# A change to a kernel

A Trainium2 kernel in raw Bass. Each change is traced through the code before it is run; then its result is given, and at the end why.

## The inputs

From the reference program:

~~~python
D_MODEL = 1024
BATCH = 1
SEQ = 1024
DEPTH = 2
RMS_EPS = 1e-5
CONV_WIDTH = 4
MLSTM_HEADS = 4
MLSTM_DH = D_MODEL // (2 * MLSTM_HEADS)
MLSTM_W = MLSTM_HEADS * MLSTM_DH
MLSTM_CHUNK = 64
DIFF_HEADS = 4
DIFF_DH = D_MODEL // (4 * DIFF_HEADS)
DIFF_DV = 2 * DIFF_DH
DIFF_QK_W = DIFF_HEADS * DIFF_DH
DIFF_W = DIFF_HEADS * DIFF_DV
Q_BLOCK = 128
AB_SPLITS = (2 * MLSTM_W, MLSTM_W, MLSTM_W, MLSTM_HEADS, MLSTM_HEADS,
             2 * DIFF_QK_W, 2 * DIFF_QK_W, DIFF_W)
AB_IN = sum(AB_SPLITS)
AB_OUT_IN = MLSTM_W + DIFF_W
SSM_INNER = 2 * D_MODEL
SSM_HEADDIM = 64
SSM_HEADS = SSM_INNER // SSM_HEADDIM
SSM_STATE = 128
SSM_GROUPS = 8
SSM_HPG = SSM_HEADS // SSM_GROUPS
SSM_CONV_CH = SSM_INNER + 2 * SSM_GROUPS * SSM_STATE
SSM_IN = SSM_INNER + SSM_CONV_CH + SSM_HEADS
SSM_CHUNK = 64
D_FF = 4 * D_MODEL
kernel_name = "hybrid_mlstm_diffattn_mamba2"
~~~

The reference program's inputs, by name, type and shape:

~~~text
x: float32 [1, 1024, 1024]
norm_mix_g: float32 [2, 1024]
norm_mlp_g: float32 [2, 1024]
ab_w_in: float32 [1, 1024, 3592]
ab_conv_w: float32 [1, 4, 1024]
ab_conv_b: float32 [1, 1024]
ab_i_bias: float32 [1, 4]
ab_f_bias: float32 [1, 4]
ab_mnorm_g: float32 [1, 512]
ab_lam_q1: float32 [1, 64]
ab_lam_k1: float32 [1, 64]
ab_lam_q2: float32 [1, 64]
ab_lam_k2: float32 [1, 64]
ab_dnorm_g: float32 [1, 512]
ab_w_out: float32 [1, 1024, 1024]
ssm_w_in: float32 [1, 1024, 6176]
ssm_conv_w: float32 [1, 4, 4096]
ssm_conv_b: float32 [1, 4096]
ssm_dt_bias: float32 [1, 32]
ssm_a_log: float32 [1, 32]
ssm_d: float32 [1, 32]
ssm_norm_g: float32 [1, 2048]
ssm_w_out: float32 [1, 2048, 1024]
mlp_w1: float32 [2, 1024, 4096]
mlp_w2: float32 [2, 4096, 1024]
final_g: float32 [1024]
~~~

## The kernel

This version passes the check below. Parts that the changes do not touch are left out, as marked.

~~~python
from contextlib import ExitStack, contextmanager
import numpy as np
import concourse.bass as bass
from concourse import mybir
F32 = mybir.dt.float32
F32R = mybir.dt.float32r
ALU = mybir.AluOpType
ACT = mybir.ActivationFunctionType
AX = mybir.AxisListType
P = 128
HALF = 512
D = 1024
T = 1024
KD = D // P
NC = T // P
# ... lines 16 to 37 left out
class Tally:
# ... lines 39 to 41 left out
    def next(self, sem, by=1):
        key = sem.name
        self.rel[key] = self.rel.get(key, 0) + by
        value = self.base.get(key, 0) + self.rel[key]
        if self.i is not None:
            value = self.i * self.per[key] + value
        return value
    def skip(self, sem, by=1):
        self.rel[sem.name] = self.rel.get(sem.name, 0) + by
    def loop(self, n, body):
        engine, base = self.e, self.base
        for key, v in self.rel.items():
            base[key] = base.get(key, 0) + v
        self.rel, self.e = {}, Silent()
        body(0)
        self.per, self.rel, self.e = self.rel, {}, engine
        with engine.Fori(0, n) as i:
            self.i = i
            body(i)
        for key, v in self.per.items():
            base[key] = base.get(key, 0) + n * v
        self.rel, self.per, self.i = {}, None, None
def trunk(nc, x, norm_mix_g, norm_mlp_g, ab_w_in, ab_conv_w, ab_conv_b, ab_i_bias, ab_f_bias,
# ... lines 65 to 67 left out
    with ExitStack() as ctx:
# ... lines 69 to 72 left out
        X = sb("X", [P, KD, T])
        HH = sb("HH", [P, KD, T], F32R)
        HL = sb("HL", [P, KD, T], F32R)
# ... lines 76 to 81 left out
        gains = sb("gains", [P, 4, KD])
# ... lines 83 to 100 left out
        y_hi, y_lo = z_hi[:, 0:2, :], z_hi[:, 2:4, :]
        gate_hi, gate_lo = (z_hi[:, m, 0:KD * 36].rearrange("p (k n) -> p k n", k=KD) for m in range(2))
# ... lines 103 to 120 left out
        pair = [ctx.enter_context(nc.psum_tensor(f"pair{k}", [P, 2, HALF], F32)) for k in range(4)]
        w_loaded = [sem(f"w_loaded{s}") for s in range(2)]
        w_split = [sem(f"w_split{s}") for s in range(2)]
        unit_done = [sem(f"unit_done{s}") for s in range(2)]
        part_done = [sem(f"part_done{s}") for s in range(4)]
        pair_free = [sem(f"pair_free{s}") for s in range(4)]
        dve_done, act_done, pool_done = (sem(f"{n}_done") for n in ("dve", "act", "pool"))
# ... lines 128 to 130 left out
        turned_done = [sem(f"turned_done{s}") for s in range(2)]
        x_read = [sem(f"x_read{s}") for s in range(2)]
# ... lines 133 to 212 left out
        v_turned = sem("v_turned")
        values_ready = sem("values_ready")
        vd_ready = sem("vd_ready")
        vd_turned = sem("vd_turned")
# ... lines 217 to 225 left out
        y_ready = sem("y_ready")
# ... lines 227 to 236 left out
        def load_unit(t, slot, dst, src):
            t.e.wait_ge(w_split[slot], t.next(w_split[slot]))
            t.e.sem_inc(begun, 1)
            t.e.dma_start(dst, src).then_inc(w_loaded[slot], 16)
        def split_unit(t, slot):
            t.e.wait_ge(w_loaded[slot], t.next(w_loaded[slot], 16))
            t.e.wait_ge(unit_done[slot], t.next(unit_done[slot]))
# ... lines 244 to 246 left out
            t.e.tensor_tensor(w_lo[:, slot, :], w_raw[:, slot, :], w_hi[:, slot, :].bitcast(F32),
                              ALU.subtract).then_inc(w_split[slot], 1)
        def products(t, ps, m, slot, col, rhs_hi, rhs_lo, first, last):
            for w, r in ((w_hi, rhs_hi), (w_hi, rhs_lo), (w_lo, rhs_hi)):
                for n in range(2):
                    ins = t.e.matmul(ps[0:m, n, :], w[:, slot, col:col + m], r[:, n * HALF:(n + 1) * HALF],
                                     start=first and w is w_hi and r is rhs_hi,
                                     stop=last and w is w_lo)
            return ins
        def project(t, slot, ks=range(KD), fresh=False):
            if 0 in ks:
                t.e.wait_ge(w_split[slot], t.next(w_split[slot]))
                t.e.wait_ge(pair_free[slot], t.next(pair_free[slot]))
            for k in ks:
                if fresh:
                    t.e.wait_ge(low_ready, t.next(low_ready))
                ins = products(t, pair[slot], P, slot, k * P, HH[:, k, :], HL[:, k, :], k == 0, k == KD - 1)
            if KD - 1 in ks:
                ins.then_inc(unit_done[slot], 1)
# ... lines 266 to 268 left out
        def sp_x(t):
            def body(i):
                for b in range(2):
                    t.e.wait_ge(x_read[b], t.next(x_read[b]))
                    t.e.dma_start(x_in[:, b, :], x[0, bass.ds(i * 2 * P + b * P, P), :]).then_inc(x_loaded[b], 16)
            t.loop(NC // 2, body)
        def pe_x(t):
            t.e.wait_ge(const_ready, t.next(const_ready))
            def body(i):
                for b in range(2):
                    t.e.wait_ge(x_loaded[b], t.next(x_loaded[b], 16))
                    t.e.wait_ge(pair_free[b], t.next(pair_free[b]))
                    for k in range(KD):
                        ins = t.e.transpose(pair[b][:, k // 4, k % 4 * P:(k % 4 + 1) * P],
                                            x_in[:, b, k * P:(k + 1) * P], ident[:, :])
                    ins.then_inc(turned_done[b], 1)
# ... lines 285 to 298 stand in the diff
            for k in range(KD):
                t.e.wait_ge(x_tile_ready, t.next(x_tile_ready))
                t.e.activation(HH[:, k, :], X[:, k, :], ACT.Copy,
                               scale=gains[:, which, k:k + 1]).then_inc(high_ready, 1)
                t.e.wait_ge(sq_used, t.next(sq_used))
                t.e.activation(squares[:, k % 2, :], X[:, k, :], ACT.Square).then_inc(sq_ready, 1)
            t.e.wait_ge(norm_sum, t.next(norm_sum))
            t.e.activation(R[:, :], flat(pair[3]), ACT.Ln, scale=1.0 / D, bias=eps_col[:, 0:1]).then_inc(act_done, 1)
            t.e.wait_ge(act_done, t.next(act_done))
            t.e.sem_inc(pair_free[3], 1)
            t.e.activation(R[:, :], R[:, :], ACT.Exp, scale=power).then_inc(r_ready, 1)
        def norm_tile(t, which, k):
            t.e.wait_ge(high_ready, t.next(high_ready))
            t.e.scalar_tensor_tensor(out=HL[:, k, :], in0=X[:, k, :], scalar=gains[:, which, k:k + 1],
# ... lines 313 to 322 left out
            if k == KD - 1:
                t.e.sem_inc(sum_ready, 1)
        def add_tile(t, k, p, norm):
            if norm is None:
                t.e.tensor_tensor(X[:, k, :], X[:, k, :], flat(pair[p]), ALU.add).then_inc(pair_free[p], 1)
            else:
                t.e.tensor_tensor(X[:, k, :], X[:, k, :], flat(pair[p]), ALU.add).then_inc(dve_done, 1)
                t.e.wait_ge(dve_done, t.next(dve_done))
                t.e.sem_inc(pair_free[p], 1)
                t.e.sem_inc(x_tile_ready, 1)
                if k > 0:
                    norm_tile(t, norm, k - 1)
                if k == KD - 1:
                    norm_tile(t, norm, k)
        def pe_first_unit(t):
            project(t, 0, fresh=True)
            t.e.wait_ge(sum_ready, t.next(sum_ready))
            t.e.wait_ge(pair_free[3], t.next(pair_free[3]))
            for n in range(2):
                ins = t.e.matmul(pair[3][:, n, :], ones[:, :], square_sum[:, n * HALF:(n + 1) * HALF],
# ... lines 343 to 345 left out
        def sp_mlp(t, l):
            w1 = mlp_w1[l].rearrange("(k p) n -> p k n", p=P)
            w2 = mlp_w2[l].rearrange("(k p) n -> p k n", p=P)
            def body(i):
                for j in range(4):
                    load_unit(t, j % 2, w_raw[:, j % 2, :].rearrange("p (k n) -> p k n", k=KD),
                              w1[:, :, bass.ds(i * FB + j * P, P)])
                for j in range(4):
                    load_unit(t, j % 2, w_raw[:, j % 2, :].rearrange("p (k n) -> p k n", k=4),
                              w2[:, bass.ds(i * 4, 4), j * 2 * P:(j + 1) * 2 * P])
            t.loop(N_FB, body)
        def pool_units(t, n, slots):
            def body(i):
                for s in slots:
                    split_unit(t, s)
            t.loop(n, body)
# ... lines 362 to 365 left out
        def pe_mlp(t):
            def body(i, first):
                for j in range(1 if first else 0, 4):
                    project(t, j % 2)
                for j in range(4):
                    t.e.wait_ge(w_split[j % 2], t.next(w_split[j % 2]))
                    for m, k in Z_IN_TURN if j else Z_LATE:
                        p = mlp_pair(j, m)
                        if k == 0:
                            t.e.wait_ge(pair_free[p], t.next(pair_free[p]))
                        if j == 0 and m == 0:
                            t.e.wait_ge(z_low, t.next(z_low))
                        ins = products(t, pair[p], P, j % 2, k * 2 * P + m * P, z_hi[:, k, :],
                                       z_lo[:, k, :], k == 0, k == 3)
                        if k == 3:
                            ins.then_inc(unit_done[j % 2] if m else part_done[p], 1)
            body(0, True)
            t.loop(N_FB - 1, lambda i: body(i, False))
        def dve_mlp(t, norm):
            t.e.wait_ge(r_ready, t.next(r_ready))
            def body(i, norm):
                for j in range(4):
                    t.e.wait_ge(unit_done[j % 2], t.next(unit_done[j % 2]))
                    t.e.scalar_tensor_tensor(out=z[:, j % 2, :], in0=flat(pair[j % 2]), scalar=0.0, in1=R[:, :],
                                             op0=ALU.max, op1=ALU.mult).then_inc(dve_done, 1)
                    t.e.wait_ge(dve_done, t.next(dve_done))
                    t.e.sem_inc(z_ready, 1)
                    t.e.sem_inc(pair_free[j % 2], 1)
                    t.e.wait_ge(z_high, t.next(z_high))
                    t.e.tensor_tensor(z_lo[:, j, :], z[:, j % 2, :], z_hi[:, j, :].bitcast(F32),
                                      ALU.subtract).then_inc(z_low, 1)
                for j in range(4):
                    for m in range(2):
                        p = mlp_pair(j, m)
                        if m:
                            t.e.wait_ge(unit_done[j % 2], t.next(unit_done[j % 2]))
                        else:
                            t.e.wait_ge(part_done[p], t.next(part_done[p]))
                        add_tile(t, 2 * j + m, p, norm)
            t.loop(N_FB - 1, lambda i: body(i, None))
            body(N_FB - 1, norm)
        def act_mlp(t):
            def body(i):
                for j in range(4):
                    t.e.wait_ge(z_ready, t.next(z_ready))
                    t.e.activation(z[:, j % 2, :], z[:, j % 2, :], ACT.Square).then_inc(act_done, 1)
                    t.e.wait_ge(act_done, t.next(act_done))
                    t.e.activation(z_hi[:, j, :], z[:, j % 2, :], ACT.Copy).then_inc(z_high, 1)
            t.loop(N_FB, body)
# ... lines 415 to 420 left out
        qd, kd, vd = cut(1), cut(2), cut(3).rearrange("p (c e) -> p c e", c=NC)
# ... lines 422 to 425 left out
        o_t = cut(6)
        conv_y, conv_th = cut(7), cut(8)
        mq, mk = cut(9), cut(10)
        v_tok = cut(4).rearrange("p (c e) -> p c e", c=NC)
        kw_tok = cut(12).rearrange("p (c e) -> p c e", c=NC)
        c_all = conv_th.rearrange("p (c e) -> p c e", c=NC)
        h_tok = conv_y.rearrange("p (c e) -> p c e", c=NC)
        o_gate = mk
        hm_t = mq
        gate_raw = cut(13)[:, 0:KD * 36].rearrange("p (k n) -> p k n", k=KD)
        lam_rows = cut(12)[:, 0:4 * AD].rearrange("p (a n) -> p a n", a=4)
        def pair_chunks(p):
            return pair[p][:, :, :].rearrange("p a (c n) -> p (a c) n", n=P)
# ... lines 439 to 465 left out
        def pe_gates(t):
# ... lines 467 to 469 left out
            for k in range(KD):
                for w, r in ((gate_hi, HH), (gate_hi, HL), (gate_lo, HH)):
                    for n in range(2):
                        ins = t.e.matmul(pair[2][0:M, n, :], w[:, k, :], r[:, k, n * HALF:(n + 1) * HALF],
                                         start=(k == 0 and w is gate_hi and r is HH),
                                         stop=(k == KD - 1 and w is gate_lo))
# ... lines 476 to 567 left out
        def act_gates(t):
# ... lines 569 to 572 left out
            t.e.activation(rows_e[f, :], rows_f[f, :], ACT.Abs).then_inc(act_done, 1)
            t.e.wait_ge(act_done, t.next(act_done))
# ... lines 575 to 581 left out
            t.e.activation(row_w[h, :], row_w[h, :], ACT.Exp).then_inc(act_done, 1)
            t.e.wait_ge(act_done, t.next(act_done))
# ... lines 584 to 600 left out
        def halves(qb):
            return (width(qb) + HALF - 1) // HALF
        def pe_scores(t, qb, m):
            t.e.wait_ge(pair_free[2], t.next(pair_free[2]))
            part = slice(m * AD, (m + 1) * AD)
            for n in range(halves(qb)):
                w = min(HALF, width(qb) - n * HALF)
                ins = t.e.matmul(pair[2][:, n, 0:w], qd[part, qb * P:(qb + 1) * P],
                                 kd[part, n * HALF:n * HALF + w], start=True, stop=True)
# ... lines 610 to 620 left out
        def pe_values(t, qb):
            t.e.wait_ge(probs_t_ready, t.next(probs_t_ready))
            for kb in range(qb + 1):
                ins = t.e.matmul(pair[3][:, 1, 0:P], vd[:, kb, :], prob_t[:, kb * P:(kb + 1) * P],
# ... lines 625 to 654 left out
        def act_turned(t, qb, n):
            w = min(HALF, width(qb) - n * HALF)
            t.e.wait_ge(probs_turned, t.next(probs_turned))
            t.e.activation(prob_t[:, n * HALF:n * HALF + w], pair[3][:, 0, 0:w], ACT.Copy).then_inc(probs_t_ready, 1)
        def act_values(t, qb):
            t.e.wait_ge(values_ready, t.next(values_ready))
            t.e.activation(o_t[:, qb * P:(qb + 1) * P], pair[3][:, 1, 0:P], ACT.Copy).then_inc(act_done, 1)
            t.e.wait_ge(act_done, t.next(act_done))
            t.e.sem_inc(pair_free[3], 1)
        def turn(t, p, src):
            t.e.wait_ge(pair_free[p], t.next(pair_free[p]))
            for c in range(NC):
                ins = t.e.transpose(turned(p, c), src(c), ident[:, :])
            return ins
        def scaled(t, out, s, by=1.0):
            t.e.wait_ge(unit_done[s], t.next(unit_done[s]))
# ... lines 671 to 694 left out
        def dve_conv(t, out, y, th, s, w, m, beside=nothing, late=nothing):
            dve_conv_begin(t, s)
            beside()
# ... lines 698 to 709 left out
        def sp_projections(t, i, units):
            w = ab_w_in[0].rearrange("(k p) n -> p k n", p=P)
            for j, c in enumerate(units):
                load_unit(t, j % 2, w_raw[:, j % 2, :].rearrange("p (k n) -> p k n", k=KD),
                          w[:, :, bass.ds(i * P + c, P)])
        def pe_attend(t, beside):
            for qb in range(NC + 1):
                if qb < NC:
                    pe_scores(t, qb, 0)
                if qb >= 1:
                    pe_turn_probs(t, qb - 1, 0)
# ... lines 721 to 726 stand in the diff
                if qb < NC and beside:
# ... lines 728 to 733 stand in the diff
                ins = t.e.matmul(pair[2][:, n, :], ones[:, :], prob[0][0][:, n * HALF:(n + 1) * HALF],
                                 start=True, stop=True)
            ins.then_inc(o_sum, 1)
        def dve_unit(t, j, i):
            if j < 2:
                dve_conv(t, (mq, mk)[j], conv_y, conv_th, j % 2, conv_w, bass.ds(i + j * MH, 1))
                t.e.sem_inc(mqk_ready, 1)
            elif j == 2:
                scaled(t, conv_y, 0)
                t.e.sem_inc(mv_ready, 1)
# ... lines 744 to 746 left out
        def act_unit(t, j, i):
            if j < 2:
                act_conv(t, conv_y, conv_th, conv_w, conv_b, bass.ds(i + j * MH, 1))
        def dve_attend(t, i, beside):
            for qb in range(NC):
                unit = qb // 2 - 1
                col = bass.ds(i + 1 + unit * MH, 1)
                dve_scores(t, qb, 0)
                if beside and qb in (2, 4):
                    dve_conv_begin(t, unit)
                if beside and qb in (3, 5):
                    dve_conv_taps(t, conv_y, conv_w, col, (2,))
                if beside and qb == 6:
# ... lines 760 to 765 stand in the diff
                    dve_conv_silu(t, (mq, mk)[unit], conv_y, conv_th)
                    t.e.sem_inc(mqk_ready, 1)
            if beside:
                dve_unit(t, 3, i + 1)
            for _ in range(2 * halves(NC - 1)):
                t.e.wait_ge(probs_turned, t.next(probs_turned))
            t.e.tensor_scalar(bias_dist, bias_dist, SLOPE, None, ALU.mult).then_inc(dve_done, 1)
            t.e.wait_ge(dve_done, t.next(dve_done))
            t.e.sem_inc(gates_free, 1)
            t.e.wait_ge(o_rstd, t.next(o_rstd))
            t.e.tensor_tensor(o_t, o_t, prob[0][1], ALU.mult).then_inc(o_normed, 1)
            t.e.wait_ge(y_high, t.next(y_high))
            t.e.scalar_tensor_tensor(out=y_lo[:, 1, :], in0=o_t, scalar=dnorm[:, bass.ds(i, 1)],
                                     in1=y_hi[:, 1, :].bitcast(F32), op0=ALU.mult,
                                     op1=ALU.subtract).then_inc(y_ready, 1)
        def act_attend(t, i, beside):
            for qb in range(NC + 1):
# ... lines 783 to 786 left out
                if beside and qb in (2, 4):
                    act_conv_tap(t, conv_y, conv_w, conv_b, bass.ds(i + 1 + (qb // 2 - 1) * MH, 1))
                if beside and qb in (3, 5):
                    act_conv_tanh(t, conv_y, conv_th)
# ... lines 791 to 796 left out
            t.e.activation(prob[0][0], o_t, ACT.Square).then_inc(o_squared, 1)
            t.e.wait_ge(o_sum, t.next(o_sum))
            t.e.activation(prob[0][1], flat(pair[2]), ACT.Ln, scale=1.0 / DH, bias=eps_col[:, 0:1]).then_inc(act_done, 1)
            t.e.wait_ge(act_done, t.next(act_done))
# ... lines 801 to 803 left out
            t.e.activation(y_hi[:, 1, :], o_t, ACT.Copy, scale=dnorm[:, bass.ds(i, 1)]).then_inc(y_high, 1)
# ... lines 805 to 808 left out
            t.e.dma_start(inter, ab_rows[1, bass.ds(i, 1), :].to_broadcast([P, T])).then_inc(gates_here, 16)
        def sp_out(t, i):
            wo = ab_w_out[0].rearrange("(a r) n -> r a n", a=2)
            for j in range(2):
                load_unit(t, j, w_raw[:, j, :].rearrange("p (a n) -> p a n", a=2),
                          wo[bass.ds(i * P, P), :, j * HALF:(j + 1) * HALF])
        def pe_out(t, j):
            t.e.wait_ge(w_split[j], t.next(w_split[j]))
            for m in range(4):
                p = 2 + m % 2
                t.e.wait_ge(pair_free[p], t.next(pair_free[p]))
# ... lines 820 to 825 stand in the diff
                if m == 3:
                    t.e.wait_ge(unit_done[j], t.next(unit_done[j]))
                else:
                    t.e.wait_ge(part_done[p], t.next(part_done[p]))
                add_tile(t, 4 * j + m, p, norm)
# ... lines 831 to 838 stand in the diff
            for c in range(NC):
                ins = t.e.matmul(turned(3, c), mk[:, c * P:(c + 1) * P], mq[:, c * P:(c + 1) * P],
                                 start=True, stop=True)
            ins.then_inc(qk_done, 1)
            t.e.wait_ge(kw_ready, t.next(kw_ready))
            t.e.wait_ge(v_tok_ready, t.next(v_tok_ready))
            t.e.wait_ge(pair_free[2], t.next(pair_free[2]))
            for c in range(NC - 1):
                t.e.matmul(turned(2, c), kw_tok[:, c, :], v_tok[:, c, :], start=True, stop=True)
                ins = t.e.matmul(pair[2][:, 1, 3 * P + c:3 * P + c + 1], kw_tok[:, c, :], ones[:, 0:1],
                                 start=True, stop=True)
            ins.then_inc(state_parts, 1)
            project(t, 1)
            if out:
                t.e.wait_ge(y_ready, t.next(y_ready, 2))
                pe_out(t, 0)
# ... lines 855 to 858 left out
            for c in range(NC):
                w = gate_w[:, c * P:(c + 1) * P]
                q = mq[:, c * P:(c + 1) * P]
                t.e.matmul(turned(3, c), w, v_tok[:, c, :], start=True, stop=(c == 0))
                if c > 0:
                    t.e.matmul(turned(3, c), q, c_all[:, c, :], start=False, stop=True)
                ins = t.e.matmul(pair[2][:, 0, c:c + 1], w, ones[:, 0:1], start=True, stop=(c == 0))
                if c > 0:
                    ins = t.e.matmul(pair[2][:, 0, c:c + 1], q, n_all[:, c:c + 1], start=False, stop=True)
            ins.then_inc(num_ready, 1)
            if out:
                pe_out(t, 1)
            project(t, 0)
# ... lines 872 to 878 stand in the diff
            t.e.tensor_tensor(chunks(gate_w), chunks(gate_w), g_col.to_broadcast([P, NC, P]), ALU.add).then_inc(dve_done, 1)
            t.e.wait_ge(dve_done, t.next(dve_done))
            t.e.scalar_tensor_tensor(out=chunks(gate_w), in0=chunks(gate_w), scalar=0.0,
                                     in1=causal[:, :, :].to_broadcast([P, NC, P]), op0=ALU.min,
                                     op1=ALU.add).then_inc(decay_ready, 1)
            t.e.wait_ge(k_turned, t.next(k_turned))
            t.e.tensor_tensor(kw_tok, pair_chunks(3), gate_cols[:, 1, :, bass.ds(i, 1)].to_broadcast([P, NC, P]),
                              ALU.mult).then_inc(dve_done, 1)
            t.e.wait_ge(dve_done, t.next(dve_done))
            t.e.sem_inc(pair_free[3], 1)
# ... lines 889 to 930 left out
            t.e.tensor_tensor(h_tok, pair_chunks(3),
# ... lines 932 to 939 left out
            t.e.tensor_reduce(den[:, 2, :], kw_tok, AX.X, ALU.add).then_inc(h_squared, 1)
# ... lines 941 to 945 left out
            scaled(t, o_t, 0)
# ... lines 947 to 949 left out
            t.e.scalar_tensor_tensor(out=hm_t, in0=o_gate, scalar=1.0, in1=flat(pair[3]), op0=ALU.add,
                                     op1=ALU.mult).then_inc(dve_done, 1)
            t.e.wait_ge(dve_done, t.next(dve_done))
            t.e.sem_inc(pair_free[3], 1)
            t.e.sem_inc(hm_ready, 1)
            t.e.wait_ge(y_high, t.next(y_high))
            t.e.scalar_tensor_tensor(out=y_lo[:, 0, :], in0=hm_t, scalar=mnorm[:, bass.ds(i, 1)],
                                     in1=y_hi[:, 0, :].bitcast(F32), op0=ALU.mult,
                                     op1=ALU.subtract).then_inc(y_ready, 1)
        def act_mlstm(t, i):
# ... lines 960 to 968 stand in the diff
            t.e.wait_ge(k_turned, t.next(k_turned))
            t.e.activation(o_gate, conv_in[:, 3:3 + T], ACT.Tanh, scale=0.5).then_inc(mo_tanh, 1)
            t.e.wait_ge(h_squared, t.next(h_squared))
            t.e.activation(den[:, 3, :], den[:, 2, :], ACT.Ln, scale=1.0 / DH, bias=eps_col[:, 0:1]).then_inc(act_done, 1)
            t.e.wait_ge(act_done, t.next(act_done))
            t.e.activation(den[:, 3, :], den[:, 3, :], ACT.Exp, scale=-0.5).then_inc(h_rstd, 1)
# ... lines 975 to 983 stand in the diff
            t.e.wait_ge(rows_made, t.next(rows_made, 2))
            t.e.dma_start(ab_rows[0], neg_g[0:MH, :]).then_inc(rows_kept, 16)
            t.e.dma_start(ab_rows[1], inter_row[0:MH, :]).then_inc(rows_kept, 16)
            t.e.wait_ge(rows_kept, t.next(rows_kept, 32))
            sp_gate_rows(t, 0)
            w = ab_w_in[0].rearrange("(k p) n -> p k n", p=P)
            for s, c in ((1, C_DK), (0, C_DV)):
                load_unit(t, s, w_raw[:, s, :].rearrange("p (k n) -> p k n", k=KD), w[:, :, c:c + P])
            def body(i):
                sp_projections(t, i + 1, U_MLSTM)
                w = ab_w_in[0].rearrange("(k p) n -> p k n", p=P)
                for j, c in enumerate((C_DQ, C_DK)):
                    load_unit(t, j, w_raw[:, j, :].rearrange("p (k n) -> p k n", k=KD), w[:, :, bass.ds((i + 1) * P + c, P)])
                    if j == 0:
                        sp_gate_rows(t, i + 1)
                sp_out(t, i)
                load_unit(t, 0, w_raw[:, 0, :].rearrange("p (k n) -> p k n", k=KD), w[:, :, bass.ds((i + 1) * P + C_DV, P)])
            t.loop(MH - 1, body)
# ... lines 1002 to 1007 left out
                split_unit(t, s)
        def pe_ab(t):
            for j in range(1, 5):
                project(t, j % 2)
            pe_gate_cols(t)
            pe_mlstm(t, False)
            def body(i):
                t.e.wait_ge(qk_ready, t.next(qk_ready))
                pe_attend(t, True)
                pe_mlstm(t, True)
# ... lines 1018 to 1026 stand in the diff
            def body(i):
                dve_attend(t, i, True)
# ... lines 1029 to 1034 stand in the diff
            act_mlstm(t, 0)
            def body(i):
                act_attend(t, i, True)
                act_mlstm(t, i + 1)
            t.loop(MH - 1, body)
            act_attend(t, MH - 1, False)
        C_Z, C_X, C_B, C_C = 0, INNER, 2 * INNER, 2 * INNER + G * NS
        C_DT = C_C + G * NS
        M_B, M_C = INNER // P, INNER // P + G
        c_t, b_t = cut(0), cut(1)
        x_t = [cut(2), cut(3)]
# ... lines 1046 to 1057 left out
        dt_raw = cut(9)[:, 0:KD * SH].rearrange("p (k n) -> p k n", k=KD)
        def sp_ssm_small(t):
            w = ssm_w_in[0].rearrange("(k p) n -> p k n", p=P)
            col = dict(allow_slow_non_contiguous=True)
            t.skip(resid_ready, max(ssm_at - 1, 0))
# ... lines 1063 to 1074 left out
        def pe_steps(t):
            t.e.wait_ge(gate_split, t.next(gate_split))
            t.e.wait_ge(pair_free[2], t.next(pair_free[2]))
            for k in range(KD):
                for w, r in ((gate_hi, HH), (gate_hi, HL), (gate_lo, HH)):
                    for n in range(2):
                        ins = t.e.matmul(pair[2][0:SH, n, :], w[:, k, 0:SH], r[:, k, n * HALF:(n + 1) * HALF],
                                         start=(k == 0 and w is gate_hi and r is HH),
                                         stop=(k == KD - 1 and w is gate_lo))
            ins.then_inc(gates_done, 1)
        def pe_step_cols(t):
            t.e.wait_ge(rows_turn, t.next(rows_turn))
            t.e.wait_ge(pair_free[3], t.next(pair_free[3]))
            for q, row in enumerate((dt_row, a_row, wa_row)):
                for c in range(NC):
                    at = q * NC * SH + c * SH
                    ins = t.e.transpose(pair[3][:, at // HALF, at % HALF:at % HALF + SH], row[0:SH, c * P:(c + 1) * P],
# ... lines 1092 to 1151 left out
        def act_steps(t):
# ... lines 1153 to 1156 left out
            t.e.activation(u_row[h, :], dt_row[h, :], ACT.Abs).then_inc(act_done, 1)
            t.e.wait_ge(act_done, t.next(act_done))
            t.e.activation(u_row[h, :], u_row[h, :], ACT.Exp, scale=-1.0).then_inc(act_done, 1)
            t.e.wait_ge(act_done, t.next(act_done))
# ... lines 1161 to 1166 left out
            t.e.activation(wa_row[h, :], wa_row[h, :], ACT.Exp).then_inc(act_done, 1)
            t.e.wait_ge(act_done, t.next(act_done))
            t.e.sem_inc(rows_turn, 1)
            t.e.activation(ea_row[h, :], a_row[h, :], ACT.Exp).then_inc(act_done, 1)
            t.e.wait_ge(act_done, t.next(act_done))
            t.e.sem_inc(ea_ready, 1)
            t.e.sem_inc(srows_made, 1)
        def sp_ssm(t):
            w = ssm_w_in[0].rearrange("(k p) n -> p k n", p=P)
            wo = ssm_w_out[0].rearrange("(q a p) n -> q p a n", a=2, p=P)
            def unit(s, at):
                load_unit(t, s, w_raw[:, s, :].rearrange("p (k n) -> p k n", k=KD), w[:, :, at])
            def out_unit(i, j):
                load_unit(t, j, w_raw[:, j, :].rearrange("p (a n) -> p a n", a=2),
                          wo[bass.ds(i, 1), :, :, j * HALF:(j + 1) * HALF].rearrange("q p a n -> (q p) a n"))
# ... lines 1182 to 1225 left out
            t.loop(G - 2, lambda i: group(i + 1, True, True))
# ... lines 1227 to 1236 left out
        def pe_ssm_out(t, j):
            t.e.wait_ge(w_split[j], t.next(w_split[j]))
            for m, p in enumerate(OUT_PAIRS[j]):
                t.e.wait_ge(pair_free[p], t.next(pair_free[p]))
                for k in range(2):
                    ins = products(t, pair[p], P, j, k * HALF + m * P, y_hi[:, k, :], y_lo[:, k, :], k == 0, k == 1)
                ins.then_inc(unit_done[j] if m == 3 else part_done[p], 1)
        def dve_ssm_out(t, j, lo, hi, norm=None):
            for m in range(lo, hi):
                p = OUT_PAIRS[j][m]
                if m == 3:
                    t.e.wait_ge(unit_done[j], t.next(unit_done[j]))
                else:
                    t.e.wait_ge(part_done[p], t.next(part_done[p]))
                add_tile(t, 4 * j + m, p, norm)
        def pe_ssm(t):
# ... lines 1253 to 1268 left out
            def group(out, more):
                project(t, 0)
                project(t, 1)
                if not out:
                    pe_step_cols(t)
                t.e.wait_ge(bc_ready, t.next(bc_ready, 2))
                turn(t, 2, lambda c: b_t[:, c * P:(c + 1) * P]).then_inc(b_turned, 1)
                t.e.wait_ge(pair_free[3], t.next(pair_free[3]))
                for c in range(NC):
                    ins = t.e.matmul(turned(3, c), b_t[:, c * P:(c + 1) * P], c_t[:, c * P:(c + 1) * P],
                                     start=True, stop=True)
                ins.then_inc(cb_done, 1)
                t.e.wait_ge(x_ready, t.next(x_ready))
                turn(t, 2, lambda c: x_t[0][:, c * P:(c + 1) * P]).then_inc(x_turned, 1)
# ... lines 1283 to 1291 stand in the diff
                    t.e.wait_ge(pair_free[2 + m], t.next(pair_free[2 + m]))
                    for c in range(NC - 1):
# ... lines 1294 to 1300 stand in the diff
                y(1)
                if more:
                    project(t, 0)
                t.e.wait_ge(y_squares, t.next(y_squares))
                t.e.wait_ge(pair_free[2], t.next(pair_free[2]))
                for n in range(2):
                    ins = t.e.matmul(pair[2][:, n, :], ones[:, :], z_t[0][:, n * HALF:(n + 1) * HALF],
                                     start=True, stop=True)
                ins.then_inc(y_sum, 1)
                if more:
                    project(t, 1)
            project(t, 1)
            group(False, True)
            t.loop(G - 2, lambda i: group(True, True))
            group(True, False)
            t.e.wait_ge(y_ready, t.next(y_ready, 2))
            pe_ssm_out(t, 0)
            pe_ssm_out(t, 1)
        def dve_ssm(t, norm):
            def conv(out, s, m, beside=nothing, late=nothing):
                dve_conv(t, out, ssm_y, ssm_th, s, sconv_w, m, beside, late)
            def group(i, out, more):
# ... lines 1323 to 1329 left out
                def times_dt(m):
                    t.e.wait_ge(x_turned, t.next(x_turned))
                    t.e.tensor_tensor(x_dt[:, :, m * P:(m + 1) * P].rearrange("p c (r e) -> p c r e", r=2),
                                      pair_chunks(2).rearrange("p c (r e) -> p c r e", r=2),
# ... lines 1334 to 1364 left out
                t.e.scalar_tensor_tensor(out=chunks(cb), in0=causal[:, :, :].to_broadcast([P, NC, P]), scalar=0.0,
                                         in1=pair_chunks(3), op0=ALU.is_ge, op1=ALU.mult).then_inc(dve_done, 1)
# ... lines 1367 to 1426 left out
                def low(m):
                    t.e.wait_ge(y_high, t.next(y_high))
                    t.e.scalar_tensor_tensor(out=y_lo[:, m, :], in0=y_t[m], scalar=snorm[:, bass.ds(i * 2 + m, 1)],
                                             in1=y_hi[:, m, :].bitcast(F32), op0=ALU.mult,
                                             op1=ALU.subtract).then_inc(y_ready, 1)
# ... lines 1432 to 1438 left out
            t.loop(G - 2, lambda i: group(i + 1, True, True))
# ... lines 1440 to 1442 left out
        def act_ssm(t):
            def conv(m):
                act_conv(t, ssm_y, ssm_th, sconv_w, sconv_b, m)
            def decays(i, r):
                m = r % 2
                t.e.wait_ge(mix_here[m], t.next(mix_here[m], 16))
                for c in range(NC):
                    part = slice(c * P, (c + 1) * P)
                    t.e.activation(mix[m][:, part], mix[m][:, part], ACT.Relu, scale=-1.0,
                                   bias=step_cols[:, 1, c, bass.ds(i * HPG + r, 1)]).then_inc(act_done, 1)
                t.e.wait_ge(act_done, t.next(act_done, NC))
                t.e.activation(mix[m], mix[m], ACT.Exp, scale=-1.0).then_inc(decay_exp, 1)
            def group(i, more):
                conv(bass.ds(i * 2, 1))
                t.e.wait_ge(b_turned, t.next(b_turned))
                t.e.activation(b_tok, pair_chunks(2), ACT.Copy).then_inc(act_done, 1)
                t.e.wait_ge(act_done, t.next(act_done))
# ... lines 1460 to 1476 left out
                t.e.activation(z_t[1], flat(pair[2]), ACT.Ln, scale=1.0 / GW, bias=eps_col[:, 0:1]).then_inc(act_done, 1)
                t.e.wait_ge(act_done, t.next(act_done))
                t.e.sem_inc(pair_free[2], 1)
                t.e.activation(z_t[1], z_t[1], ACT.Exp, scale=-0.5).then_inc(y_rstd, 1)
                for m in range(2):
                    t.e.wait_ge(y_normed, t.next(y_normed))
                    t.e.activation(y_hi[:, m, :], y_t[m], ACT.Copy, scale=snorm[:, bass.ds(i * 2 + m, 1)]).then_inc(y_high, 1)
# ... lines 1484 to 1486 left out
            t.loop(G - 2, lambda i: group(i + 1, True))
# ... lines 1488 to 1491 left out
        def pe_final(t):
            t.e.wait_ge(resid_ready, t.next(resid_ready))
            for c in range(NC):
                b = c % 4
                t.e.wait_ge(pair_free[b], t.next(pair_free[b]))
                for k in range(KD):
                    ins = t.e.transpose(pair[b][:, k // 4, k % 4 * P:(k % 4 + 1) * P],
                                        X[:, k, c * P:(c + 1) * P], ident[:, :])
                ins.then_inc(turned_done[c % 2], 1)
        def act_final(t):
            for c in range(NC):
                b = c % 4
                t.e.wait_ge(turned_done[c % 2], t.next(turned_done[c % 2]))
                t.e.activation(sq_out[:, c % 2, :], pair[b][:, :, :].rearrange("p a n -> p (a n)"), ACT.Square,
                               accum_out=ss[:, c:c + 1]).then_inc(act_done, 1)
                t.e.wait_ge(act_done, t.next(act_done))
                t.e.activation(rstd[:, c:c + 1], ss[:, c:c + 1], ACT.Ln, scale=1.0 / D,
                               bias=eps_col[:, 0:1]).then_inc(act_done, 1)
                t.e.wait_ge(act_done, t.next(act_done))
# ... lines 1511 to 1535 left out
        def _(sp):
# ... lines 1537 to 1546 left out
            t.skip(resid_ready, n_phases - 1 - (max(ssm_at - 1, 0) + 1 if "ssm" in phases else 0))
            sp_final(t)
        @block.gpsimd
        def _(pool):
# ... lines 1551 to 1563 left out
            for s in range(2):
                pool.sem_inc(w_split[s], 1)
                pool.sem_inc(unit_done[s], 1)
                pool.sem_inc(x_read[s], 1)
# ... lines 1568 to 1582 left out
        def _(pe):
            t = Tally(pe)
            for s in range(2):
                t.skip(w_split[s])
# ... lines 1587 to 1597 left out
            t.skip(resid_ready, n_phases)
# ... lines 1599 to 1615 left out
                    act_gates(t)
                    act_ab(t)
                if ph == "ssm":
                    act_steps(t)
                    act_ssm(t)
                if ph[:3] == "mlp":
                    act_mlp(t)
            act_final(t)
        @block.vector
        def _(dve):
            t = Tally(dve)
# ... lines 1627 to 1632 stand in the diff
            t.e.sem_inc(x_tile_ready, KD)
            for k in range(KD):
                norm_tile(t, which[phases[0]], k)
            for n, ph in enumerate(phases):
                norm = which[phases[n + 1]] if n + 1 < n_phases else None
                if ph == "ab":
                    dve_gates(t)
                    t.e.wait_ge(rows_kept, t.next(rows_kept, 32))
                    dve_ab(t, norm)
                if ph == "ssm":
                    dve_steps(t)
# ... lines 1644 to 1667 left out
~~~

## The check

Each version is built for the chip and then run in the instruction-level simulator with its race detector on. The run must end, and the outputs must be finite and agree with the reference within bounds. A version can fail by a data race, a semaphore race, a deadlock, NaN or inf, wrong values, a read of memory that it has not written, or a refusal by the build. The simulator fills memory that was never written with NaN and refuses most reads of bytes that still belong to an earlier tile.

## Change 1, to the kernel above

~~~diff
--- before.py
+++ after.py
@@ -285,14 +285,22 @@
             t.loop(NC // 2, body)
         def act_x(t):
             def body(i):
-                for b in range(2):
-                    t.e.wait_ge(turned_done[b], t.next(turned_done[b]))
-                    t.e.sem_inc(x_read[b], 1)
-                    t.e.activation(X[:, :, bass.ds(i * 2 * P + b * P, P)],
-                                   pair[b][:, :, :].rearrange("p a (c n) -> p (a c) n", n=P),
-                                   ACT.Copy).then_inc(pair_free[b], 1)
+                t.e.wait_ge(turned_done[0], t.next(turned_done[0]))
+                t.e.sem_inc(x_read[0], 1)
+                t.e.activation(X[:, :, bass.ds(i * 2 * P, P)],
+                               pair[0][:, :, :].rearrange("p a (c n) -> p (a c) n", n=P),
+                               ACT.Copy).then_inc(pair_free[0], 1)
             t.loop(NC // 2, body)
             t.e.drain().then_inc(resid_ready, 1)
+        def dve_x(t):
+            def body(i):
+                t.e.wait_ge(turned_done[1], t.next(turned_done[1]))
+                t.e.sem_inc(x_read[1], 1)
+                t.e.tensor_copy(X[:, :, bass.ds(i * 2 * P + P, P)],
+                                pair[1][:, :, :].rearrange("p a (c n) -> p (a c) n", n=P)).then_inc(dve_done, 1)
+                t.e.wait_ge(dve_done, t.next(dve_done))
+                t.e.sem_inc(pair_free[1], 1)
+            t.loop(NC // 2, body)
         squares = cut(0, 2).rearrange("p (b n) -> p b n", b=2)
         square_sum = cut(2)
         def act_norm(t, which, power=-0.5):
@@ -721,6 +729,8 @@
                 if qb < NC:
                     if beside:
                         project(t, qb // 2 % 2, range(4 * (qb % 2), 4 * (qb % 2) + 2))
+                    elif 1 <= qb <= EARLY:
+                        pe_out_early(t, qb - 1)
                     pe_scores(t, qb, 1)
                 if qb >= 1 and halves(qb - 1) > 1:
                     pe_turn_probs(t, qb - 1, 1)
@@ -728,6 +738,7 @@
                     project(t, qb // 2 % 2, range(4 * (qb % 2) + 2, 4 * (qb % 2) + 4))
                 if qb >= 1:
                     pe_values(t, qb - 1)
+        def pe_head_sum(t):
             t.e.wait_ge(o_squared, t.next(o_squared))
             t.e.wait_ge(pair_free[2], t.next(pair_free[2]))
             for n in range(2):
@@ -760,6 +771,8 @@
                     dve_unit(t, 2, i + 1)
                 dve_scores(t, qb, 1)
                 dve_probs(t, qb)
+                if not beside and 1 <= qb <= EARLY:
+                    dve_out_early(t, qb - 1)
                 if beside and qb in (2, 4):
                     dve_conv_taps(t, conv_y, conv_w, col, (0, 1))
                 if beside and qb in (3, 5):
@@ -820,6 +833,24 @@
                 for k in range(2):
                     ins = products(t, pair[p], P, j, k * HALF + m * P, y_hi[:, k, :], y_lo[:, k, :], k == 0, k == 1)
                 ins.then_inc(unit_done[j] if m == 3 else part_done[p], 1)
+        EARLY = 6
+        def pe_out_early(t, k):
+            j, m = k // 4, k % 4
+            if m == 0:
+                t.e.wait_ge(w_split[j], t.next(w_split[j]))
+            if k == 0:
+                t.e.wait_ge(y_ready, t.next(y_ready))
+            t.e.wait_ge(pair_free[k % 2], t.next(pair_free[k % 2]))
+            products(t, pair[k % 2], P, j, m * P, y_hi[:, 0, :], y_lo[:, 0, :], True, True).then_inc(part_done[k % 2], 1)
+        def dve_out_early(t, k):
+            t.e.wait_ge(part_done[k % 2], t.next(part_done[k % 2]))
+            add_tile(t, k, k % 2, None)
+        def pe_out_late(t, j):
+            for m in range(4):
+                p = 2 + m % 2
+                t.e.wait_ge(pair_free[p], t.next(pair_free[p]))
+                ins = products(t, pair[p], P, j, HALF + m * P, y_hi[:, 1, :], y_lo[:, 1, :], True, True)
+                ins.then_inc(unit_done[j] if m == 3 else part_done[p], 1)
         def dve_out(t, j, ms=range(4), norm=None):
             for m in ms:
                 p = 2 + m % 2
@@ -831,8 +862,10 @@
         def pe_mlstm(t, out):
             t.e.wait_ge(mqk_ready, t.next(mqk_ready, 2))
             turn(t, 3, lambda c: mk[:, c * P:(c + 1) * P]).then_inc(k_turned, 1)
+            if out:
+                pe_head_sum(t)
             t.e.wait_ge(mv_ready, t.next(mv_ready))
-            turn(t, 2, lambda c: conv_y[:, c * P:(c + 1) * P]).then_inc(v_turned, 1)
+            turn(t, 1, lambda c: conv_y[:, c * P:(c + 1) * P]).then_inc(v_turned, 1)
             if out:
                 project(t, 0)
             t.e.wait_ge(pair_free[3], t.next(pair_free[3]))
@@ -872,7 +905,7 @@
             t.e.wait_ge(h_ready, t.next(h_ready))
             turn(t, 3, lambda c: h_tok[:, c, :]).then_inc(h_turned, 1)
             t.e.wait_ge(vd_ready, t.next(vd_ready))
-            turn(t, 2, lambda c: o_t[:, c * P:(c + 1) * P]).then_inc(vd_turned, 1)
+            turn(t, 1, lambda c: o_t[:, c * P:(c + 1) * P]).then_inc(vd_turned, 1)
         def dve_mlstm(t, i, out):
             t.e.wait_ge(gates_here, t.next(gates_here, 32))
             g_col = gate_cols[:, 0, :, bass.ds(i, 1)]
@@ -960,9 +993,9 @@
             t.e.wait_ge(decay_ready, t.next(decay_ready))
             t.e.activation(gate_w, gate_w, ACT.Exp).then_inc(decay_exp, 1)
             t.e.wait_ge(v_turned, t.next(v_turned))
-            t.e.activation(v_tok, pair_chunks(2), ACT.Copy).then_inc(act_done, 1)
+            t.e.activation(v_tok, pair_chunks(1), ACT.Copy).then_inc(act_done, 1)
             t.e.wait_ge(act_done, t.next(act_done))
-            t.e.sem_inc(pair_free[2], 1)
+            t.e.sem_inc(pair_free[1], 1)
             t.e.sem_inc(v_tok_ready, 1)
             t.e.wait_ge(mo_ready, t.next(mo_ready))
             t.e.wait_ge(qk_done, t.next(qk_done))
@@ -975,9 +1008,9 @@
             t.e.wait_ge(hm_ready, t.next(hm_ready))
             t.e.activation(y_hi[:, 0, :], hm_t, ACT.Copy, scale=mnorm[:, bass.ds(i, 1)]).then_inc(y_high, 1)
             t.e.wait_ge(vd_turned, t.next(vd_turned))
-            t.e.activation(vd, pair_chunks(2), ACT.Copy).then_inc(act_done, 1)
+            t.e.activation(vd, pair_chunks(1), ACT.Copy).then_inc(act_done, 1)
             t.e.wait_ge(act_done, t.next(act_done))
-            t.e.sem_inc(pair_free[2], 1)
+            t.e.sem_inc(pair_free[1], 1)
         U_MLSTM = (C_MQ, C_MK, C_MV, C_MO)
         def sp_ab(t):
             sp_projections(t, 0, U_MLSTM + (C_DQ,))
@@ -1018,9 +1051,12 @@
             t.loop(MH - 1, body)
             t.e.wait_ge(qk_ready, t.next(qk_ready))
             pe_attend(t, False)
-            t.e.wait_ge(y_ready, t.next(y_ready, 2))
-            pe_out(t, 0)
-            pe_out(t, 1)
+            pe_head_sum(t)
+            for k in range(EARLY, KD):
+                pe_out_early(t, k)
+            t.e.wait_ge(y_ready, t.next(y_ready))
+            pe_out_late(t, 0)
+            pe_out_late(t, 1)
         def dve_ab(t, norm):
             t.e.wait_ge(dist_ready, t.next(dist_ready))
             dve_mlstm(t, 0, False)
@@ -1029,6 +1065,8 @@
                 dve_mlstm(t, i + 1, True)
             t.loop(MH - 1, body)
             dve_attend(t, MH - 1, False)
+            for k in range(EARLY, KD):
+                dve_out_early(t, k)
             dve_out(t, 0, norm=norm)
             dve_out(t, 1, norm=norm)
         def act_ab(t):
@@ -1283,9 +1321,14 @@
                 if out:
                     t.e.wait_ge(y_ready, t.next(y_ready, 2))
                     pe_ssm_out(t, 0)
+                else:
+                    project(t, 1)
                 t.e.wait_ge(x_ready, t.next(x_ready))
                 turn(t, 2, lambda c: x_t[1][:, c * P:(c + 1) * P]).then_inc(x_turned, 1)
-                project(t, 1)
+                if out:
+                    project(t, 1)
+                else:
+                    project(t, 0, range(4))
                 t.e.wait_ge(b_tok_ready, t.next(b_tok_ready))
                 t.e.wait_ge(xw_ready, t.next(xw_ready))
                 for m in range(2):
@@ -1294,7 +1337,10 @@
                         ins = t.e.matmul(turned(2 + m, c), b_tok[:, c, :], x_w[:, c, m * P:(m + 1) * P],
                                          start=True, stop=True)
                     ins.then_inc(state_parts, 1)
-                project(t, 0)
+                if out:
+                    project(t, 0)
+                else:
+                    project(t, 0, range(4, KD))
                 y(0)
                 if out:
                     pe_ssm_out(t, 1)
@@ -1627,6 +1673,7 @@
             for s in range(2):
                 t.skip(unit_done[s])
             t.e.wait_ge(const_ready, t.next(const_ready))
+            dve_x(t)
             t.e.wait_ge(small_loaded, t.next(small_loaded, 64))
             which = {"ab": 0, "ssm": 1, "mlp0": 2, "mlp1": 3}
             t.e.wait_ge(resid_ready, t.next(resid_ready))
~~~

### Trace

1. The hunks in order.
- `act_x` keeps only b=0: `turned_done[0]`, `x_read[0]`, `pair[0]`, even token blocks of `X`.
- New `dve_x` takes b=1: `turned_done[1]`, `x_read[1]`, `pair[1]`, odd blocks, `dve_done`, `pair_free[1]`.
- `pe_attend` gains `pe_out_early(qb - 1)` for qb 1..6 without `beside`; its tail becomes `pe_head_sum`.
- `dve_attend` gains `dve_out_early(qb - 1)` for qb 1..6.
- New `EARLY`, `pe_out_early`, `dve_out_early`, `pe_out_late`: pairs 0/1 for the y[0] half of the output product, pairs 2/3 for the y[1] half.
- `pe_mlstm` and `act_mlstm` move the v and vd turns from `pair[2]` to `pair[1]`, and the head sum after the k turn.
- `pe_ab` and `dve_ab` end with early tiles 6 and 7, then the late ones.
- `pe_ssm`'s first group moves `project(t, 1)` and splits `project(t, 0)`.
- The DVE block calls `dve_x(t)` before waiting on `resid_ready`.

2. Copying into `X`. `pe_x` increments `turned_done[1]` once per trip, four trips, so it ends at 4. DVE waits 1, 2, 3, 4 in its own Tally. The operand is legal: VectorE reads fp32 PSUM and writes SBUF. PE needs `pair_free[1]` for the next trip, which DVE raises after waiting for its own copy's completion. `x_read[1]` is raised after the transposes are complete, so SP may overwrite `x_in[:, 1, :]` safely. These handshakes hold.

3. Does `resid_ready` now cover too little? `t.e.drain().then_inc(resid_ready, 1)` on ACT covers only even blocks. DVE runs `dve_x` to the end, with `dve_done` waited after each copy, then waits for `resid_ready`, then does `sem_inc(x_tile_ready, KD)`. ACT's first reads of `X` in the norm wait on `x_tile_ready`, so both halves are ordered before them. No race arises there.

4. The counts that were removed from ACT. `Tally.next` advances the engine's own record only where it is called. Before the change, ACT's loop called `t.next(turned_done[b])` for both b, and `loop` added `n * v` = 4 to each base. Now ACT's loop calls it only for `turned_done[0]`: base 4 for slot 0, nothing for slot 1. Who else on ACT uses `turned_done[1]`? `act_final` does: `t.e.wait_ge(turned_done[c % 2], t.next(turned_done[c % 2]))`. The diff adds no `t.skip(turned_done[1], ...)` to ACT. Omitted lines are unchanged, and a compensating skip there would have made the passing version's final waits too high.

5. The final phase by hand. PE's `pe_final` increments `turned_done[c % 2]`:
- c=0 takes slot 0 from 4 to 5. ACT waits for 5, correct.
- c=1 takes slot 1 from 4 to 5. ACT's Tally yields 1, and the semaphore has stood at 4 since the input phase. The wait passes at once.
- c=3, 5, 7: ACT waits for 2, 3, 4 where 6, 7, 8 are due. All are met already.

After the c=1 wait comes `t.e.activation(sq_out[:, c % 2, :], pair[b]..., ACT.Square, ...)` with b=1, reading both banks of `pair[1]`. PE's eight transposes for c=1 write those banks. Is another edge present? ACT's previous wait, `turned_done[0]` at 5, proves only the c=0 transposes. The `act_done` waits are ACT's own. The edge for c=2 (slot 0 at 6) would imply c=1 done, but it stands after the c=1 read. So nothing orders the read after the writes. The Trainium skill's page on PSUM states that a TensorE write and a ScalarE read on one bank and quadrant at once is a collision, so timing luck gives no safety.

6. Could luck in timing hide it? PE may well finish c=1 while ACT squares c=0, so values might be right. The race detector looks for an ordering edge and there is none. For c=5, `pair[1]` is reused; PE waits for its release, and ACT's premature read at c=5 again lacks an edge to PE's c=5 writes.

7. The pair moves, for an earlier fault. In the looped attention, slot 1 receives mk at qb 2-3 and mo at qb 6-7. The v turn on `pair[1]` waits for `pair_free[1]`, which DVE gives through `dve_unit(t, 3, i + 1)`. That step precedes the `o_rstd` wait, so there is no cycle with `pe_head_sum`. The head sum needs `o_squared`, made by ACT after its attention loop, and `pair_free[2]`; the k turn before it needs `mqk_ready`, given inside DVE's loop. ACT reads `pair_chunks(1)` after `v_turned` and releases `pair_free[1]`, before `project(t, 1)` overwrites it. The vd turn behaves likewise, released before the next use of pair 1.

8. Early output tiles. k=0 takes `w_split[0]` and one `y_ready`, covering `y_lo[:, 0, :]` of the last head, which DVE wrote after `y_high`. k=4 takes `w_split[1]`. The last `y_ready` is taken before `pe_out_late`. The total is two, as before. Columns: early uses `m * P`, late uses `HALF + m * P`, matching k=0 and k=1 of `pe_out`. `unit_done[j]` is raised only by the late m=3, so the weight slot is held. DVE adds tiles 0..7 early; the late adds to the same `X` tiles follow. The early add to tile 7 is followed by tile 0's add with a waited `dve_done` before tile 7 is read again. PE at qb issues early(qb-1) before scores(qb, 1), and DVE consumes it after those scores, so no cycle appears.

9. SSM's first group. The unit order after the two initial projections remains slot 1, then slot 0, with `range(4)` and `range(4, KD)` giving a full accumulation, and the waits and `unit_done` each taken once. The matmuls between the halves target pairs 2 and 3, so `pair[0]`'s open group keeps its bits. DVE's release points are partly omitted; the printed lines show no cycle.

10. Weighing. Steps 7 to 9 find nothing earlier. The fault from steps 4 and 5 is certain: ACT's tally of `turned_done[1]` is four short, so `act_final` reads `pair[1]` (and `pair[3]` at c=3 and c=7) without an order against PE's transposes. Stale values are possible too, but the missing edge exists on every schedule. The forecast is a data race between PE's transposes and ACT's Square in the final phase.

Verdict before the run: it fails with a data race (chance of passing: 4 in 100).

### Result

The version failed with a data race.

~~~text
PsumBankConflict: PSUM bank conflict (core 0): Activation READ(pair1) and the earlier PE WRITE(pair1) both use PSUM bank 2, partitions 0-31, and nothing orders them: the earlier instruction is PE instruction #12652 and engine Activation is only synchronized with PE instructions through #12648.
Prior Instruction I-6573 :  PE Matmult out=[dt.float32@pair1_set+384:[[1024, 128], [1, 128]]] in=[dt.float32@ident_set:[[128, 128], [1, 128]], dt.float32@X_set+3200:[[8192, 128], [1, 128]]] start_tensor_calc=True stop_tensor_calc=True is_transpose=True tile_size=(128, 128) tile_position=(0, 0) 
Current Instruction I-7866 : ACT Activation wait:S[turned_done1]>=1 out=[dt.float32@scratch_set+11264:[[14336, 128], [1, 1024]], dt.float32@ss_set+1:[[8, 128], [1, 1]]] in=[dt.float32@pair1_set:[[1024, 128], [1, 1024]], 0, 1, 0] func=ActivationFunctionType.Square  update:S[act_done]++1
~~~

## Trying a fix

Steps 4 and 5 found this fault: ACT's wait is `turned_done1>=1`, where 5 is due, so its Square reads `pair1` beside PE write #12652. ACT's record needs the four increments that `dve_x` now consumes. No other printed wait has lost its count.

~~~diff
--- before.py
+++ after.py
@@ -292,4 +292,5 @@
                                ACT.Copy).then_inc(pair_free[0], 1)
             t.loop(NC // 2, body)
+            t.skip(turned_done[1], NC // 2)
             t.e.drain().then_inc(resid_ready, 1)
         def dve_x(t):
~~~

After `loop` has cleared its record, the skip adds `NC // 2` = 4, so ACT's final waits on slot 1 become 5, 6, 7 and 8, exactly PE's totals. No instruction is added, so no cycle can arise. The run already reached the second Square of `act_final`, so earlier orderings held. The remaining risk is the left-out final code of DVE and SP, or wrong output values that the race hid. Chance of passing: 93 in 100.

The patched version passed the check.

The pass confirms that ACT's final waits on slot 1 were four short. The patch cures the fault and gives up no part of the change; the same skip at the head of `act_final` would serve too. "No instruction is added, so no cycle can arise" is false as a rule: four waits now ask for more, and each is met because PE raises it. The patched version was not run on a chip.

## Why change 1 failed

The deciding rule is in the code: a `Tally` value is an absolute count kept per engine, and `loop` adds n·v only for semaphores that its body names. Before the change, `act_x` named both slots of `turned_done`, which kept the later waits right. The skill's PSUM page makes a TensorE write and a ScalarE read in one bank and quadrant at once a hardware error with wrong data. A chip is therefore exposed whenever the two overlap; how often they would was not measured.

The trace in hindsight. Steps 4 and 5 decided it, and both hold. The passing run bears out step 4's argument that no unseen `skip` exists, since with one the final waits would be too high. Step 7 rested on left-out lines for the release inside `dve_unit(t, 3, i + 1)`, and step 9 on the omitted DVE releases. The patched version keeps those pair moves, early tiles and the SSM reordering, so the simulator found no fault in them together.

To carry over. When a wait on a semaphore moves from one engine to another and each engine keeps its own running count, check every later wait of the old engine on that semaphore and whether its count still includes the increments it no longer waits for.
